# A change to a kernel

A Trainium2 kernel in Tile. Each change is traced through the code before it is run; then its result is given, and at the end why.

## The inputs

From the reference program:

~~~python
D_MODEL = 1024
BATCH = 1
SEQ = 512
DEPTH = 1
DEC_BATCH = 8
DEC_SEQ = 1
PAST_LEN = 4096
PAGE_SIZE = 128
POOL_WINDOWS = (2, 4, 8, 16)
N_POOL_GROUPS = len(POOL_WINDOWS)
POOL_GROUP_DIM = D_MODEL // 8
POOL_DIM = N_POOL_GROUPS * POOL_GROUP_DIM
POOL_STATE = max(POOL_WINDOWS) - 1
SSD_HEAD_DIM = 64
SSD_HEADS = D_MODEL // SSD_HEAD_DIM
SSD_DIM = SSD_HEADS * SSD_HEAD_DIM
SSD_GROUPS = 2
SSD_STATE = 128
SSD_CONV = 4
SSD_CHUNK = 128
CONV_DIM = SSD_DIM + 2 * SSD_GROUPS * SSD_STATE
MIX_DIM = POOL_DIM + SSD_DIM
IN_DIM = POOL_DIM + SSD_DIM + CONV_DIM + SSD_HEADS
FFN_DIM = 2816
EPS = 1e-6
kernel_name = "hymba_pool_ssd_macaron_step"
_drawn_inputs = setup_inputs
def setup_inputs(seed: int = 0) -> dict:
    key = jax.random.key(seed)
    ks = jax.random.split(key, 24)
    f32 = jnp.float32
    nrm = lambda k, shape, s: jax.random.normal(k, shape, f32) * s
    gain = lambda k, shape: 1.0 + 0.05 * jax.random.normal(k, shape, f32)
    dt0 = jnp.exp(jax.random.uniform(ks[13], (DEPTH, SSD_HEADS), f32,
                                     np.log(1e-3).astype(np.float32), np.log(1e-1).astype(np.float32)))
    return {
        "x_prompt": nrm(ks[0], (BATCH, SEQ, D_MODEL), 1.0),
        "x_sample": nrm(ks[1], (DEC_BATCH, DEC_SEQ, D_MODEL), 1.0),
        "state_pool": nrm(ks[2], (DEPTH, DEC_BATCH, POOL_STATE, POOL_DIM), 1.0),
        "state_conv": nrm(ks[3], (DEPTH, DEC_BATCH, SSD_CONV - 1, CONV_DIM), 1.0),
        "state_ssm": nrm(ks[4], (DEPTH, DEC_BATCH, SSD_HEADS, SSD_HEAD_DIM, SSD_STATE), 0.1),
        "ffn1_norm": gain(ks[5], (DEPTH, D_MODEL)),
        "ffn1_w_gate": nrm(ks[6], (DEPTH, D_MODEL, FFN_DIM), D_MODEL ** -0.5),
        "ffn1_w_up": nrm(ks[7], (DEPTH, D_MODEL, FFN_DIM), D_MODEL ** -0.5),
        "ffn1_w_down": nrm(ks[8], (DEPTH, FFN_DIM, D_MODEL), FFN_DIM ** -0.5),
        "mix_norm": gain(ks[9], (DEPTH, D_MODEL)),
        "w_in": nrm(ks[10], (DEPTH, D_MODEL, IN_DIM), D_MODEL ** -0.5),
        "w_pool": nrm(ks[11], (DEPTH, N_POOL_GROUPS, POOL_GROUP_DIM, POOL_GROUP_DIM), POOL_GROUP_DIM ** -0.5),
        "pool_scale": gain(ks[12], (DEPTH, POOL_DIM)),
        "conv_w": nrm(ks[14], (DEPTH, SSD_CONV, CONV_DIM), SSD_CONV ** -0.5),
        "conv_b": nrm(ks[15], (DEPTH, CONV_DIM), 0.01),
        "dt_bias": dt0 + jnp.log(-jnp.expm1(-dt0)),
        "a_log": jnp.log(jax.random.uniform(ks[16], (DEPTH, SSD_HEADS), f32, 1.0, 16.0)),
        "d_skip": gain(ks[17], (DEPTH, SSD_HEADS)),
        "ssd_norm": gain(ks[18], (DEPTH, SSD_DIM)),
        "w_out": nrm(ks[19], (DEPTH, MIX_DIM, D_MODEL), MIX_DIM ** -0.5),
        "ffn2_norm": gain(ks[20], (DEPTH, D_MODEL)),
        "ffn2_w_gate": nrm(ks[21], (DEPTH, D_MODEL, FFN_DIM), D_MODEL ** -0.5),
        "ffn2_w_up": nrm(ks[22], (DEPTH, D_MODEL, FFN_DIM), D_MODEL ** -0.5),
        "ffn2_w_down": nrm(ks[23], (DEPTH, FFN_DIM, D_MODEL), FFN_DIM ** -0.5),
        "final_norm": gain(jax.random.fold_in(key, 99), (D_MODEL,)),
    }
def setup_inputs(seed=0):
    import zlib
    import numpy as np
    out = dict(_drawn_inputs(seed))
    spreads = {}
    factors = {'pool_scale': 3.169, 'conv_b': 3.067, 'd_skip': 2.942, 'ffn2_norm': 3.977}
    for name, (base, spread) in spreads.items():
        noise = np.random.default_rng([zlib.crc32(name.encode()), seed]).standard_normal(out[name].shape)
        drawn = base * np.exp(spread * noise) if base else spread * noise
        out[name] = __import__('jax').numpy.asarray(drawn.astype(out[name].dtype))
    for name, factor in factors.items():
        out[name] = (out[name] * factor).astype(out[name].dtype)
    return out
~~~

## The kernel

This version passes the check below. Parts that the changes do not touch are left out, as marked.

~~~python
from collections import namedtuple
from contextlib import ExitStack, nullcontext
import numpy as np
import concourse.bass as bass
import concourse.tile as tile
from concourse import mybir
from concourse._compat import with_exitstack
F32 = mybir.dt.float32
F32R = mybir.dt.float32r
AF = mybir.ActivationFunctionType
ALU = mybir.AluOpType
PSUM = bass.MemoryType.PSUM
DRAM = bass.MemoryType.DRAM
P = 128
D = 1024
SEQ = 512
NS = 8
NT = SEQ + NS
HB = NT // 2
HALVES = (slice(0, HB), slice(HB, NT))
KD = D // P
FFN = 2816
KF = FFN // P
EPS = 1e-6
NH = 16
CH = 128
NC = SEQ // CH
WINDOWS = (2, 4, 8, 16)
PAST = 15
NX = 8
CHUNKS = (8, 8, 6)
LOW_ON_DVE = ((2, 0), (3, 0), (KF - 1, 1))
ON_ACT = 4
BEHIND_COPY = {1: {4: (2, 7)}, 2: {4: (2, 7), 9: ((0, 3), 1), 11: (10, 1), 20: (19, 1)}}
BEHIND_LOW = (2, 10), *((2, (c, d)) for c in range(2) for d in range(1 - c, 4))
TQ = HB // 4
QUARTERS = slice(0, HB // 2), slice(HB // 2, HB)
STATES = ((1, 1, 1, 1), (6, 17, 19, 20, 21), 4)
OUT_LOW_BY_DMA = ((1, 0), (1, 1))
LOW_BY_DMA = {1: (2, 3, 4, 5, 6), 2: (*range(7), 9, 11)}
CONV_PLAN = (
    "b0 b1 d0 b2 b3 x0 x1 v0 d1 x2 x3 d2 X0 p0 y0 c0 A0 k0 p1 x4 m0 x5 B0 c1 p2 m1 A1 x6 c2 A2 B1 x7 X1 m2 A3"
)
GATE_PLAN = (
    "z0 B2 A4 z1 B3 p3 r2 z2 B4 r2 z3 c3 A5 s2 s2 z4 m3 B5 s2 A6 z5 e0 s2 G0 z6 A7 s2 z7 B6 s2 o0 H0 B7 o1 G1 o2 "
    "o3 g0 g1 H1 g2 g3"
)
LAST_PLAN = "h0 h2 h1 n0 h3 n1 n2 n3"
SAMPLE_U = 3 + SEQ
LU = SAMPLE_U + 4 * NS
SAMPLE_P = PAST + SEQ
LP = SAMPLE_P + 16 * NS
VEC = {}
_o = 0
for _n, _w in (("ffn1_norm", KD), ("mix_norm", KD), ("ffn2_norm", KD), ("final_norm", KD), ("pool_scale", 4),
               ("conv_w", 48), ("conv_b", 12), ("ssd_norm", NX), ("d_skip", NX), ("a_log", NX)):
    VEC[_n] = _o
    _o += _w
NVEC = _o
@with_exitstack
def tile_trunk_step(ctx: ExitStack, tc: tile.TileContext, ins: dict, outs: dict):
    nc = tc.nc
    def pool(name, side, **kw):
        return tc.alloc_tile_pool(name=name, bufs=1, side=side, reuse_waits="tile", **kw)
    cst = ctx.enter_context(tc.tile_pool(name="cst", bufs=1, side="left"))
    act = ctx.enter_context(tc.tile_pool(name="act", bufs=1, side="left"))
    wp = ctx.enter_context(tc.tile_pool(name="wp", bufs=3, side="right"))
    tmp = ctx.enter_context(tc.tile_pool(name="tmp", bufs=2, side="right"))
    dr = ctx.enter_context(tc.tile_pool(name="dr", bufs=1, space=DRAM))
    ps = [None]
    def bank(name):
        return ps[0].tile([P, 512], F32, tag="ps", name=name)
    vx = act.tile([P, NVEC + KD * NT], F32, tag="h", name="h")
    vec = vx[:, :NVEC]
    h = vx[:, NVEC:].rearrange("p (d t) -> p d t", d=KD)
    def v(name, i, n=P):
        return vec[:n, VEC[name] + i : VEC[name] + i + 1]
    ones = cst.tile([P, P], F32, tag="ones", name="ones")
    nc.vector.memset(ones, 1.0)
    eps = cst.tile([P, 1], F32, tag="eps", name="eps")
    nc.vector.memset(eps, EPS)
    def queued(*ins):
        stack = ExitStack()
        for i in ins:
            stack.enter_context(tc.issue_after(i))
        return stack
    raws = wp.tile([P, 2, 2, 1024], F32, tag="raw", bufs=1, name="raw")
    turns = []
    def raw_pair(name):
        if name != "2_2":
            turns.append(name)
        return raws[:, len(turns) % 2]
    half, ends, added = [], [], []
    def raw_tile(name):
        if not half:
            t = raw_pair(name)
            half.extend([t[:, 1], t[:, 0]])
        return half.pop()
    homes, third = [], []
    def w3_tile(tag, dt, name):
        return homes[-1][0].tile([P, 1024], dt, tag=tag, bufs=1, name=name)
    def weight_homes(n, name, hp, nb, tags):
        if hp is wp:
            popped = len(homes) > 1
            hp, nb, tags = homes.pop(0) if popped else homes[0]
            if third and not popped:
                third.append(name)
                if len(third) % 3 == 0:
                    return tuple(t[:, :n] for t in third[0])
        return tuple(hp.tile([P, 1024], F32R, tag=t, bufs=nb, name=f"{t}_{name}")[:, :n] for t in tags)
    def split(src, n, name, hp, nb, tags, then=()):
        hi, lo = weight_homes(n, name, hp, nb, tags)
        h, l = hi, lo
        if len(src.shape) == 3:
            h, l = (t.rearrange("p (j c) -> p j c", j=src.shape[1]) for t in (hi, lo))
        cast = nc.scalar.copy(h, src)
        with queued(*then):
            low = nc.vector.tensor_tensor(out=l, in0=src, in1=h.bitcast(F32), op=ALU.subtract)
        ends[:] = cast.ins, low.ins
        return hi, lo
    def load_unit(src, n, name, then=()):
        raw = raw_tile(name)[:, :n]
        nc.sync.dma_start(out=raw, in_=src)
        return split(raw, n, name, wp, 3, ("whi", "wlo"), then)
    def mm3(ps, whi, wlo, xhi, xlo, start, stop, pin=False, **kw):
        first = nc.tensor.matmul(ps, whi, xhi, start=start, stop=False, **kw)
        if pin:
            tc.keep_in_program_order(first)
        nc.tensor.matmul(ps, whi, xlo, start=False, stop=False, **kw)
        nc.tensor.matmul(ps, wlo, xhi, start=False, stop=stop, **kw)
    def mm_low_last(ps, whi, wlo, xhi, xlo, start, pin=False, **kw):
        for k, w in enumerate(whi):
            for x in (xhi[k], xlo[k]):
                mm = nc.tensor.matmul(ps, w, x, start=start, stop=False, **kw)
                if pin:
                    tc.keep_in_program_order(mm)
                start = pin = False
        for k, w in enumerate(wlo):
            nc.tensor.matmul(ps, w, xhi[k], start=False, stop=k == len(wlo) - 1, **kw)
    def ws(w, k, m=P):
        return w[:, k * m : (k + 1) * m]
    def stat(name):
        return (act.tile([P, NT], F32, tag="acc", name=f"acc_{name}"),
                act.tile([P, NT], F32, tag="r", name=f"r_{name}"))
    def new_x(xp, name):
        xh = xp.tile([P, KD, NT], F32R, tag="xa", bufs=2, name=f"xh_{name}")
        xl = xp.tile([P, KD, NT], F32R, tag="xa", bufs=2, name=f"xl_{name}")
        return xh, xl, *stat(name)
    def prep(nx, norm, d, hs, name):
        xh, xl, acc, _ = nx
        g = v(norm, d)
        nc.scalar.activation(out=xh[:, d, hs], in_=h[:, d, hs], func=AF.Copy, scale=g)
        nc.vector.scalar_tensor_tensor(out=xl[:, d, hs], in0=h[:, d, hs], scalar=g, in1=xh[:, d, hs].bitcast(F32),
                                       op0=ALU.mult, op1=ALU.subtract)
        sumsq(acc, d, hs, name)
    def sumsq(acc, d, hs, name):
        n = hs.stop - hs.start
        if d == 0:
            nc.scalar.activation(out=acc[:, hs], in_=h[:, d, hs], func=AF.Square)
        else:
            sq = tmp.tile([P, HB], F32, tag="ta", name=f"sq_{name}_{d}")
            nc.scalar.activation(out=sq[:, :n], in_=h[:, d, hs], func=AF.Square)
            added[:] = [nc.vector.tensor_tensor(out=acc[:, hs], in0=acc[:, hs], in1=sq[:, :n], op=ALU.add).ins]
    def squares(nx, wx, d, name, home=None):
        if d == 0:
            nc.scalar.activation(out=nx[2], in_=h[:, d], func=AF.Square)
            return
        sq = home
        if home is None:
            sq = wx.tile([P, 2, HB], F32, tag="ac", bufs=3, name=f"sq_{name}_{d}").rearrange("p b t -> p (b t)")
        square = nc.scalar.activation(out=sq, in_=h[:, d], func=AF.Square)
        add = nc.vector.tensor_tensor(out=nx[2], in0=nx[2], in1=sq, op=ALU.add)
        return square.ins, add.ins
    def rstd(r, acc, hs, width, name, pin=False):
        ps = bank(f"psr_{name}")[:, : hs.stop - hs.start]
        for k, sq in enumerate(acc):
            mm = nc.tensor.matmul(ps, ones, sq, start=k == 0, stop=k == len(acc) - 1)
            if pin:
                tc.keep_in_program_order(mm)
        root = nc.scalar.activation(out=r[:, hs], in_=ps, func=AF.Sqrt, bias=eps, scale=1.0 / width)
        recip = nc.vector.reciprocal(out=r[:, hs], in_=r[:, hs])
        return root.ins, recip.ins
    def rstds(nx, name, pin=False):
        for b, hs in enumerate(HALVES):
            ends = rstd(nx[3], [nx[2][:, hs]], hs, D, f"{name}{b}", pin)
        return ends
    def new_xt(xp, name):
        return (xp.tile([P, KD // 2, 7, HB], F32R, tag="xth", name=f"xth_{name}"),
                xp.tile([P, KD // 2, 7, HB], F32R, tag="xtl", name=f"xtl_{name}"), *stat(name))
    def scaled(cell, norm, j, name, halves=False):
        xg = cell(f"xg_{name}{j}")
        for d, out in ((j, xg[:, 0::3]), (j + KD // 2, xg[:, 1:3])):
            hd = h[:, d].rearrange("p (b t) -> p b t", b=2)
            for s in (slice(0, 1), slice(1, 2)) if halves else (slice(0, 2),):
                nc.scalar.activation(out=out[:, s], in_=hd[:, s], func=AF.Copy, scale=v(norm, d))
        return xg
    def sums4(xg, xd):
        nc.vector.tensor_tensor(out=xd[:, 0:2], in0=xg[:, 0::2], in1=xg[:, 3:4].to_broadcast([P, 2, HB]),
                                op=ALU.subtract)
        nc.vector.scalar_tensor_tensor(out=xd[:, 2], in0=xd[:, 1], scalar=-1.0, in1=xg[:, 0], op0=ALU.mult,
                                       op1=ALU.subtract)
        return nc.vector.scalar_tensor_tensor(out=xd[:, 3], in0=xd[:, 2], scalar=-1.0, in1=xg[:, 1], op0=ALU.mult,
                                              op1=ALU.subtract)
    def part_by_dma(hi, lo, s, home):
        nc.scalar.copy(hi, s)
        nc.scalar.activation(out=lo, in_=hi.bitcast(F32), func=AF.Copy, scale=-1.0)
        nc.gpsimd.dma_start(out=lo, in_=home, accum_op=ALU.add)
    def part(hi, lo, s):
        cast = nc.scalar.copy(hi, s)
        low = nc.vector.tensor_tensor(out=lo, in0=s, in1=hi.bitcast(F32), op=ALU.subtract)
        return cast.ins, low.ins
    def prep_pair(nx, cell, xg, j, name, late=None):
        xth, xtl, _, _ = nx
        xd = cell(f"xd_{name}{j}")
        last = sums4(xg, xd)
        def parts(s, t):
            return part(xth[:, j, t], xtl[:, j, t], s)
        first = parts(xg[:, 0:3], slice(0, 3))
        if late is not None:
            late.append(lambda: parts(xd, slice(3, 7)))
            return None
        return last.ins, *parts(xd, slice(3, 7)), *first
    Down = namedtuple("Down", "c d")
    class Ffn:
        def __init__(self, nx, i, wx, gp, direct):
            self.nx, self.i, self.wx, self.gp, self.direct = nx, i, wx, gp, direct
            self.states, self.qs = iter(()), None
            self.whole = (2,) if i == 1 else (1, 2)
            self.folded = CHUNKS[0] + CHUNKS[1]
            self.copies = {}
            self.dram, self.gs, self.pairs, self.few, self.later, self.held = {}, {}, {}, [], [], {}
            self.w, self.A, self.BE, self.ac, self.g, self.tg, self.raw, self.banks, self.behind, self.plain_kept = (
                {} for _ in range(10)
            )
        def plain_load(self, f, j=None, us=(0, 1), queue=nc.sync):
            if f not in self.raw:
                self.raw[f] = raw_pair(f"{self.i}_{f}")
            src = ins[f"w{self.i}gu"]
            for u in us:
                if j is None:
                    nc.sync.dma_start(out=self.raw[f][:, u], in_=src[2 * f + u])
                    continue
                q = (t.rearrange("p (q c) -> p q c", q=2)[:, :, j * P : j * P + P]
                     for t in (self.raw[f][:, u], src[2 * f + u]))
                queue.dma_start(out=next(q), in_=next(q))
        def parts_plain(self, f, w, x3, j):
            self.plain_banks(f, (0, 1))
            for u in range(2):
                for q in range(2):
                    wh, wl = (t[:, 2 * u + q, j * P : j * P + P] for t in w)
                    for b, slot in enumerate(((0, 1), (3, 2))):
                        xh, xl = x3 if slot[q] == 3 else (t[:, j, slot[q]] for t in self.nx[:2])
                        mm3(self.banks[f, u][b][:, :HB], wh, wl, xh, xl, j == q == 0, False, skip_group_check=True)
        def plain(self, f, xg, j, us=(0, 1), pin=False):
            self.plain_banks(f, us)
            for u in us:
                for q in range(2):
                    for b, slot in enumerate(((0, 1), (3, 2))):
                        mm = nc.tensor.matmul(self.banks[f, u][b][:, :HB], ws(self.raw[f][:, u], j + 4 * q),
                                              xg[:, slot[q]], start=j == q == 0, stop=j == 3 and q == 1,
                                              skip_group_check=True)
                        if pin and q == b == 0:
                            tc.keep_in_program_order(mm)
        def plain_banks(self, f, us):
            for u in us:
                if (f, u) not in self.banks:
                    n = f"P{self.i}_{f}{u}"
                    if f == 1 and u == 0:
                        bs = [ps[0].tile([P, 512], F32, tag="A", bufs=2, name=f"{n}{b}") for b in range(2)]
                    else:
                        t = ps[0].tile([P, 2, 512], F32, tag="BE", bufs=2, name=n)
                        bs = [t[:, 0], t[:, 1], t]
                    self.banks[f, u] = bs
        def keep(self, f, us):
            for u in us:
                t = self.plain_kept[f, u] = self.gate_home(f) if u == 0 else self.wx.tile(
                    [P, 2, HB], F32, tag="ac", bufs=3, name=f"ac{self.i}_{f}")
                bs = self.banks[f, u]
                if len(bs) == 3:
                    copied = nc.scalar.copy(t, bs[2][:, :, :HB])
                else:
                    for b in range(2):
                        copied = nc.scalar.copy(t[:, b], bs[b][:, :HB])
            return copied.ins
        def gate_home(self, f):
            if f % 2 == 0:
                if f not in self.pairs:
                    self.pairs[f] = self.wx.tile([P, 4, HB], F32, tag="gq", name=f"gq{self.i}_{f}")
                return self.pairs[f][:, 0::3]
            return self.pairs[f - 1][:, 1:3]
        def new_gs(self, name):
            return self.gp.tile([P, 2, 7, HB], F32R, tag="gs", bufs=4, name=name)
        def cells(self, name):
            t = self.new_gs(name).rearrange("p a s t -> p (a s) t")
            return [t[:, 4 * k : 4 * k + 4] for k in (2, 1, 0)]
# ... lines 296 to 315 left out
        def plain_out(self, f):
            tg = self.plain_kept[f, 0]
            scaled = nc.vector.tensor_tensor(out=tg, in0=tg, in1=self.nx[3].rearrange("p (b t) -> p b t", b=2),
                                             op=ALU.mult)
            nc.scalar.activation(out=tg, in_=tg, func=AF.Silu)
            up = self.plain_kept[f, 1] if (f, 1) in self.plain_kept else self.banks[f, 1][2][:, :, :HB]
            nc.vector.scalar_tensor_tensor(out=tg, in0=up, scalar=-1.0, in1=tg, op0=ALU.mult, op1=ALU.mult)
            if f and self.i == 1:
                self.later.append(lambda: self.keep_g(f, tg))
            else:
                self.keep_g(f, tg)
            return scaled.ins
        def load(self, f, first, then, by_dma):
# ... lines 329 to 339 left out
            with queued(*first):
                if (f, 0) not in LOW_ON_DVE or (i, f) == (2, 2):
                    d1 = weight_homes(1024, f"{n}a", wp, 3, ("whi", "wlo"))
                    hi, lo = d1
                    n2 = 512 if isinstance(f, int) or f.d == 3 else 0
                    with queued(*self.ahead(f)):
                        nc.scalar.copy(hi, raw[:, 0])
                    nc.scalar.activation(out=lo[:, n2:], in_=hi[:, n2:].bitcast(F32), func=AF.Copy, scale=-1.0)
                    nc.gpsimd.dma_start(out=lo[:, n2:], in_=drams[0][:, n2:], accum_op=ALU.add)
                    if n2:
                        nc.vector.tensor_tensor(out=lo[:, :n2], in0=raw[:, 0, :n2], in1=hi[:, :n2].bitcast(F32), op=ALU.subtract)
                else:
                    d1 = split(raw[:, 0], 1024, f"{n}a", wp, 3, ("whi", "wlo"))
            with queued(*then, *(ends if by_dma and i == 1 else ())):
                self.sums(f, n, src, raw, d1, by_dma)
        def ahead(self, f):
            at = BEHIND_COPY[self.i].get(f)
            return () if at is None else (self.copies[at],)
        def sums(self, f, n, src, raw, d1, by_dma):
            i, wx = self.i, self.wx
            s1 = wx.tile([P, 2, 512], F32, tag="sw", bufs=3 - i, name=f"s1_{n}")
            s2 = wx.tile([P, 2, 512], F32, tag="sw", bufs=2, name=f"s2_{n}") if i == 1 else None
# ... lines 362 to 385 left out
            s1 = s1.rearrange(flat)
            if len(s2.shape) == 3 or i == 1:
                s2 = s2.rearrange(flat)
            with tc.high_priority() if by_dma else nullcontext():
# ... lines 390 to 400 left out
        def quarter(self, f):
            src = self.held[f]
            n = f"{self.i}_{f}b"
            if self.qs is None:
                hi, lo = (self.wx.tile([P, 512], F32R, tag=t, name=f"{t}_{n}") for t in ("qhi", "qlo"))
# ... lines 406 to 415 left out
        def product(self, f, p):
            js = range(KD // 2)
            if f not in self.A:
                self.load(f, *self.behind.get(f, ((), (), False)))
                n = f"{self.i}_{f}"
                self.A[f] = ps[0].tile([P, 512], F32, tag="A", bufs=2, name=f"A{n}")
                self.BE[f] = ps[0].tile([P, 2, 512], F32, tag="BE", bufs=2, name=f"BE{n}")
                self.ac[f] = [self.wx.tile([P, 2, HB], F32, tag="ac", bufs=3, name=f"ac{n}_{q}") for q in range(2)]
            if p != 1 and 4 not in self.w[f]:
                self.quarter(f)
            slot, dst, opens = {1: (0, 0, True), 2: (1, 1, True), 5: (3, 2, True), 6: (5, 0, False),
                                3: (2, 2, False), 7: (4, 0, False), 4: (6, 0, False)}[p]
            opens = opens and (p != 2 or f in self.whole)
            out = self.A[f] if dst == 0 else self.BE[f][:, dst - 1]
            (whi, wlo), k = self.w[f][p]
# ... lines 431 to 436 left out
            wh, wl = ([ws(w, k[j]) for j in js] for w in (whi, wlo))
            pin = self.i == 1 or f != 1
            if self.i == 2:
                mm_low_last(out[:, :HB], wh, wl, *xs, opens, pin, skip_group_check=True)
# ... lines 441 to 453 left out
        def sum(self, f):
            be, a = self.BE[f][:, :, :HB], self.ac[f][0]
            s = slice(0, 2) if f in self.whole else slice(1, 2)
            nc.vector.tensor_tensor(out=be[:, s], in0=be[:, s], in1=a[:, s], op=ALU.add)
            return be
# ... lines 459 to 486 left out
        def close(self, f):
            if not isinstance(f, int):
                r = self.nx[3].rearrange("p (b t) -> p b t", b=2)
                hd = h[:, 2 * f.d + 1].rearrange("p (b t) -> p b t", b=2)
                c = self.ac[f][1]
                nc.vector.scalar_tensor_tensor(out=c[:, 0], in0=self.A[f][:, :HB], scalar=0.5, in1=r[:, 0],
                                               op0=ALU.mult, op1=ALU.mult)
                nc.vector.tensor_tensor(out=hd, in0=c, in1=hd, op=ALU.add)
                return
            first, out = self.silu(f)
            nc.vector.tensor_tensor(out=out[:, 0], in0=self.A[f][:, :HB], in1=first, op=ALU.mult)
            self.keep_g(f, out)
        def scales(self, pin=False):
            return rstds(self.nx, f"f{self.i}", pin)
# ... lines 501 to 530 left out
        def down(self, c, lo, hi, after):
            n = hi - lo
            banks, units = {}, {}
            def part(d, ks):
                if d not in units:
                    with queued(*(self.closed if after is not None and d == 2 else ())):
                        units[d] = load_unit(ins[f"w{self.i}d"][d, :, lo * P : hi * P], n * P, f"{self.i}d{d}_{c}")
                    n1 = f"dn{self.i}_{d}_{c}"
                    if after is not None and d == 2:
                        banks[d] = [bank(f"{n1}{b}")[:, :HB] for b in range(2)]
                    else:
                        t = ps[0].tile([P, 2, 512], F32, tag="BE", bufs=2, name=n1)
# ... lines 543 to 548 left out
            def done(d):
                t = self.wx.tile([P, 2, HB], F32, tag="ac", bufs=3, name=f"td{self.i}_{d}_{c}")
# ... lines 551 to 573 left out
        def down_by_half(self, c, lo, after, wd):
            n = KF - lo
            banks, units = {}, []
            for d in range(KD):
# ... lines 578 to 586 left out
                hi, lw = (wd.tile([P, n * P], F32R, tag=t, bufs=KD - 4, name=f"{t}_{name}") for t in ("dhi", "dlo"))
# ... lines 588 to 590 left out
            def part(d, b, ks):
                if (d, b) not in banks:
                    if b == 0 and d in (2, 3):
                        banks[d, b] = bank(f"dh{self.i}_{d}{b}")
                    elif d % 2:
                        banks[d, b] = ps[0].tile([P, 512], F32, tag="A", bufs=2, name=f"dh{self.i}_{d}{b}")
                    else:
                        t = ps[0].tile([P, 2, 512], F32, tag="BE", bufs=2, name=f"dh{self.i}_{d}{b}")
# ... lines 599 to 604 left out
            def done(d, b):
                hs = HALVES[b]
                t = self.wx.tile([P, 2, HB], F32, tag="ac", bufs=3, name=f"th{self.i}_{d}{b}")[:, 0]
                for c in QUARTERS if (d, b) == (KD - 1, 1) else (slice(0, HB),):
                    cs = slice(hs.start + c.start, hs.start + c.stop)
                    nc.vector.scalar_tensor_tensor(out=t[:, c], in0=banks[d, b][:, c], scalar=-0.5, in1=self.nx[3][:, cs],
                                                   op0=ALU.mult, op1=ALU.mult)
                    nc.vector.tensor_tensor(out=h[:, d, cs], in0=t[:, c], in1=h[:, d, cs], op=ALU.add)
                after(d, b, hs)
# ... lines 614 to 619 left out
    def ffn_psum(name):
        ps[0] = tc.alloc_tile_pool(name=name, bufs=2, space=PSUM, reuse_waits="tile")
# ... lines 622 to 632 left out
    def cell1(name):
        return room.pop().bitcast(F32)
# ... lines 635 to 637 left out
    def x_load(d):
        q = slice(NVEC + d * NT if d else 0, NVEC + (d + 1) * NT)
        nc.sync.dma_start(out=vx[:, q], in_=ins["x"][:, q])
    for j in range(KD // 2):
        x_load(j)
        ffn1.plain_load(0, j, (0,), nc.sync if j else nc.scalar)
        ffn1.plain_load(0, j, (1,))
        x_load(j + KD // 2)
        ffn1.plain_load(1, j, (0,))
        with tc.high_priority():
            xg1.append(scaled(cell1, "ffn1_norm", j, "f1", not j))
# ... lines 649 to 658 left out
        for k in ((0,), (1,), (), (2, 3))[j]:
            with queued(*squared) if k == 2 else nullcontext():
                prep_pair(nx1, cell1, xg1[k], k, "f1", late if k > 1 else None)
    ffn1.plain_load(1, us=(1,))
    with tc.high_priority():
        with queued(root):
# ... lines 665 to 677 left out
    def before1():
        xt1.release()
        w3 = pool("w3", "left")
        homes[:] = [*homes * 2, (w3, 2, ("whi", "wlo"))]
        third.append([w3_tile(t, F32R, t) for t in ("thi", "tlo")])
        xa.append(pool("xa", "left"))
    def after1(d, b, hs):
        if not nx2:
            nx2.append(new_x(xa[0], "mx"))
        prep(nx2[0], "mix_norm", d, hs, f"mx{d}{b}")
    ffn1.stream(before1, after1)
    g1.release()
    wx1.release()
    ps[0].release()
    f2 = {}
    def open_f2():
        ps[0].release()
        ffn_psum("ppf2")
        f2["wx"], f2["xt"] = pool("wx2", "right"), pool("xt2", "right")
        f2["xg"] = pool("xg2", "right")
        f2["ffn"] = Ffn(new_xt(f2["xt"], "f2"), 2, f2["wx"], None, 1)
    def cell2(name):
        return f2["xg"].tile([P, 4, HB], F32, tag="g", bufs=4, name=name)
    def fin(d, b, hs):
        nx = f2["ffn"].nx
        if b:
            with tc.high_priority():
                squares(nx, f2["wx"], d, "f2")
        j = d - KD // 2
        if j >= 0 and b:
            f2[j] = scaled(cell2, "ffn2_norm", j, "f2")
    def weight_parts(cast, low):
        src = f2["ffn"].raw[0].rearrange("p u (q c) -> p (u q) c", q=2)[:, :, : 2 * P]
        hi, lo = (f2["xg"].tile([P, 4, 2 * P], F32R, tag=t, name=t) for t in ("w0h", "w0l"))
        with queued(cast):
            nc.scalar.copy(hi, src)
        with queued(low):
            nc.vector.tensor_tensor(out=lo, in0=src, in1=hi.bitcast(F32), op=ALU.subtract)
        f2["w0"] = hi, lo
    def fill(j):
        ffn, last = f2["ffn"], j == KD // 2 - 1
        if not j:
            ffn.plain_load(0)
        if j < 2:
            ends = prep_pair(ffn.nx, cell2, f2[j], j, "f2")
            if not j:
                weight_parts(*ends[3:])
            x3 = [tmp.tile([P, HB], F32R, tag="ta", name=f"{t}{j}") for t in ("x3h", "x3l")]
            part(*x3, f2[j][:, 3])
            ffn.parts_plain(0, f2["w0"], x3, j)
            return
        ffn.plain(0, f2[j], j)
        if last:
            with tc.high_priority():
                ffn.keep(0, (0,))
        f2["ends"] = prep_pair(ffn.nx, cell2, f2[j], j, "f2")
        if last:
            with tc.high_priority(), tc.issue_after(f2["ends"][1]):
                f2["copied"] = f2["ffn"].keep(0, (1,))
    ps[0] = tc.alloc_tile_pool(name="ppm", bufs=8, space=PSUM, reuse_waits="tile")
    mixer(tc, ins, outs, dict(locals()))
    f2["xg"].release()
    xa[0].release()
    f2["ffn"].qs = w3_tile("thi", F32R, "qs"), w3_tile("tlo", F32, "room")
    third.clear()
    g2 = f2["ffn"].gp = pool("g2", "left")
    f2["ffn"].states = f2["states"](f2["ffn"].qs[1])
    with tc.high_priority():
        with queued(f2["copied"], f2["ends"][2]):
            f2["ffn"].scales()
        f2["ffn"].behind[2] = (f2["ends"][0],), (f2["ffn"].plain_out(0),), True
    last = act.tile([P, NT], F32, tag="acc", name="acc_last")
    res = []
    def before2():
        f2["xt"].release()
        f2["hg"] = pool("hg", "right")
        res.append(f2["hg"].tile([P, KD, NT], F32, tag="hg", name="hg"))
        res.append(f2["hg"].tile([P, HB], F32, tag="rl", name="r_last"))
        res.append(f2["hg"].tile([TQ, 4], F32, tag="rt", name="r_tok"))
        res.append(f2["hg"].tile([TQ, TQ], F32, tag="idt", name="idt"))
        nc.sync.dma_start(out=res[3], in_=ins["ident"][:TQ, :TQ])
        return f2["hg"]
    todo, late = [], []
    def square(d, cs):
        late.append(tmp.tile([P, HB], F32, tag="ta", name=f"sq_last{d}{cs.start}")[:, : cs.stop - cs.start])
        nc.scalar.activation(out=late[-1], in_=h[:, d, cs], func=AF.Square)
# ... lines 764 to 782 left out
    def finish(b):
# ... lines 784 to 803 left out
        def inverse(q):
            tc.keep_in_program_order(nc.vector.reciprocal(out=rl[:, q], in_=rl[:, q]))
        def out(d, n):
            tc.keep_in_program_order(
                nc.vector.tensor_tensor(out=hg[:, d : d + n, hs], in0=hg[:, d : d + n, hs],
                                        in1=factor.unsqueeze(1).to_broadcast([P, n, HB]), op=ALU.mult))
            nc.sync.dma_start(out=outs["y"][:, d : d + n, hs], in_=hg[:, d : d + n, hs])
        if not b:
            todo.extend([lambda q=q: inverse(q) for q in QUARTERS])
        spans = [(1, 2), (3, 2), (5, 2), (7, 1)] if b else [(2, 2), (4, 2), (6, 2)]
        todo.extend([lambda s=s: out(*s) for s in [(0, 2 - b), *spans]])
        return root and root.ins
    f2["ffn"].stream(before2, after2)
    for p in (ps[0], g2, homes[0][0], f2["hg"], f2["wx"]):
        p.release()
def mixer(tc, ins, outs, e):
# ... lines 820 to 828 left out
    ident = mp.tile([P, P], F32, tag="ident", name="ident")
    nc.sync.dma_start(out=ident, in_=ins["ident"])
    tri = mp.tile([P, P], F32, tag="tri", name="tri")
    nc.sync.dma_start(out=tri, in_=ins["tri"])
    sel = mp.tile([P, NH], F32, tag="sel", name="sel")
    for g in range(4):
        nc.sync.dma_start(out=sel[32 * g : 32 * g + 32], in_=ins["sel"][:32])
    rcnt = mp.tile([P, PAST], F32, tag="rcnt", name="rcnt")
    nc.sync.dma_start(out=rcnt, in_=ins["rcnt"])
    hv = mp.tile([P, 2, NH], F32, tag="hv", name="hv")
    nc.sync.dma_start(out=hv, in_=ins["hv"])
    spool = mp.tile([P, 4, NS, PAST], F32, tag="spool", name="spool")
    nc.sync.dma_start(out=spool, in_=ins["state_pool"])
    sconv = mp.tile([P, 12, NS, 3], F32, tag="sconv", name="sconv")
    nc.sync.dma_start(out=sconv, in_=ins["state_conv"])
    X = mp.tile([P, NX, NT], F32, tag="X", name="X")
    BC = mp.tile([P, 4, NT], F32, tag="BC", name="BC")
    npp = mp.tile([P, 4, PAST], F32, tag="npp", name="npp")
    ncp = mp.tile([P, 12, 3], F32, tag="ncp", name="ncp")
    def inproj(src, name):
        wh, wl = load_unit(src, D, f"in{name}", squared if name == "bc1" else ())
        bs = [bank(f"in{name}{b}") for b in range(2)]
        for b, hs in enumerate(HALVES):
            if b and name == "bc0":
                step_scale()
            for k in range(KD):
                mm3(bs[b][:, :HB], ws(wh, k), ws(wl, k), xh[:, k, hs], xl[:, k, hs], k == 0, k == KD - 1)
        return bs
    def evac(bs, buf, off, soff, sstep):
        nb = SEQ - HB
        nc.vector.tensor_tensor(out=buf[:, off : off + HB], in0=bs[0][:, :HB], in1=r[:, :HB], op=ALU.mult)
        nc.vector.tensor_tensor(out=buf[:, off + HB : off + SEQ], in0=bs[1][:, :nb], in1=r[:, HB:SEQ], op=ALU.mult)
        nc.vector.tensor_tensor(out=buf[:, soff : soff + sstep * (NS - 1) + 1 : sstep], in0=bs[1][:, nb:HB],
                                in1=r[:, SEQ:NT], op=ALU.mult)
# ... lines 863 to 870 left out
    dv = mp.tile([P, NT], F32, tag="h0", bufs=4, name="dv")
    def step_scale():
        for b, hs in enumerate(HALVES):
            for k in range(KD):
                g = slice(32 * (k % 4), 32 * (k % 4) + 32)
                mm = nc.tensor.matmul(dtb[b][g, :HB], w32[:, k], h[:, k, hs], start=k < 4, stop=k >= 4,
                                      skip_group_check=True)
                tc.keep_in_program_order(mm)
        rstds(nx2[0], "mx", True)
        for b, hs in enumerate(HALVES):
            nc.vector.tensor_tensor(out=dv[:, hs], in0=dtb[b][:, :HB], in1=r[:, hs], op=ALU.mult)
    tok = mp.tile([P, 2, NC + 1, NH], F32, tag="tok", name="tok")
    scr_dt = dr.tile([NH, NS], F32, name="scr_dt")
    scr_acs = dr.tile([NC * NH, CH], F32, name="scr_acs")
    shp = [P, NC + 1, NH]
    def token_dt():
# ... lines 887 to 890 left out
        v_, e_, s_, q_ = (mp.tile(shp, F32, tag=f"dt{n}", name=f"dt_{n}") for n in "vesq")
# ... lines 892 to 898 left out
        am = mp.tile([P, NH], F32, tag="am", name="am")
# ... lines 900 to 909 left out
        dta = mp.tile([P, NC, NH], F32, tag="dta", name="dta")
        nc.vector.tensor_tensor(out=dta, in0=dt[:, :NC], in1=am.unsqueeze(1).to_broadcast([P, NC, NH]), op=ALU.mult)
        return dta
    def token_acs(dta):
        ps = bank("psacs")
        nc.tensor.matmul(ps[:, : NC * NH], tri, dta.rearrange("p c h -> p (c h)"), start=True, stop=True)
        nc.tensor.transpose(ps[:NH, 128 : 128 + NS], tok[:NS, 0, NC], ident[:NS, :NS])
        nc.scalar.activation(out=tok[:, 1, :NC], in_=ps[:, : NC * NH].rearrange("p (c h) -> p c h", c=NC),
                             func=AF.Copy, scale=-1.0)
        dts = mp.tile([NH, NS], F32, tag="dts", name="dts")
        nc.scalar.copy(dts, ps[:NH, 128 : 128 + NS])
        nc.sync.dma_start(out=scr_dt, in_=dts)
    def head_acs():
        ps = bank("psah")
        nc.tensor.transpose(ps[: NC * NH, :CH], tok[:, 1, :NC].rearrange("p c h -> p (c h)"), ident)
        ach = mp.tile([NC * NH, CH], F32, tag="ach", name="ach")
        nc.scalar.copy(ach, ps[: NC * NH, :CH])
        nc.sync.dma_start(out=scr_acs, in_=ach)
    def conv(i, bs, dst):
        U = cv[0].tile([P, LP], F32, tag="cu", bufs=6, name=f"U{i}")
        A = cv[0].tile([P, LP], F32, tag="cu", bufs=6, name=f"A{i}")
# ... lines 931 to 935 left out
        def w(j):
            return v("conv_w", 4 * i + j)
# ... lines 938 to 946 left out
    cv, held, zbox = [None], {}, []
    catp = mp.tile([P, 2, 4, NT], F32R, tag="catp", name="catp")
    wph = mp.tile([P, NT], F32R, tag="wph", name="wph")[:, :512]
    wpo = mp.tile([P, 512], F32R, tag="wpo", name="wpo")
    def pool_weights():
        wpl = raw_tile("wpl")[:, :512]
        nc.sync.dma_start(out=wpl, in_=ins["w_pool"])
        nc.scalar.copy(wph, wpl)
        nc.vector.tensor_tensor(out=wpo, in0=wpl, in1=wph.bitcast(F32), op=ALU.subtract)
    def pooling(g):
# ... lines 957 to 961 left out
        else:
            homes = [cv[0].tile([P, LP], F32, tag="cu", bufs=6, name=f"PU{g}")]
        U = homes[0]
# ... lines 965 to 969 left out
        while step < w:
            if zbox:
                nxt = homes[2 if cur is homes[1] else 1]
            else:
                nxt = cv[0].tile([P, LP], F32, tag="cu", bufs=6, name=f"PW{g}_{step}")
# ... lines 975 to 983 left out
        def centre():
            for q in (slice(PAST + w - 1, PAST + SEQ), sx):
                nc.vector.scalar_tensor_tensor(out=cur[:, q], in0=cur[:, q], scalar=1.0 / w, in1=U[:, q],
                                               op0=ALU.mult, op1=ALU.subtract)
            for q, t in ((slice(PAST, PAST + SEQ), slice(0, SEQ)), (sx, slice(SEQ, NT))):
                nc.scalar.copy(catp[:, 0, g, t], cur[:, q])
                low = nc.vector.tensor_tensor(out=catp[:, 1, g, t], in0=cur[:, q], in1=catp[:, 0, g, t].bitcast(F32),
                                              op=ALU.subtract)
                held.setdefault("catp", []).append(low.ins)
        def mix():
            for b, hs in enumerate(HALVES):
                ps = bank(f"pm{g}{b}")
                mm3(ps[:, :HB], ws(wph, g), ws(wpo, g), catp[:, 0, g, hs], catp[:, 1, g, hs], True, True)
                sc = v("pool_scale", g)
                nc.scalar.activation(out=catp[:, 0, g, hs], in_=ps[:, :HB], func=AF.Copy, scale=sc)
                nc.vector.scalar_tensor_tensor(out=catp[:, 1, g, hs], in0=ps[:, :HB], scalar=sc,
                                               in1=catp[:, 0, g, hs].bitcast(F32), op0=ALU.mult, op1=ALU.subtract)
        return centre, mix
    sdt = mp.tile([P, NX, NS], F32, tag="sdt", name="sdt")
    sdec = cst.tile([P, NX, NS], F32, tag="sdec", name="sdec")
    sxdt = cst.tile([P, NX, NS], F32, tag="sxdt", name="sxdt")
    ysm = mp.tile([P, NX, NS], F32, tag="ysm", name="ysm")
    sbc = mp.tile([P, 2, NS], F32, tag="sbc", name="sbc")
    junk = act.tile([P, NT], F32, tag="acc", name="junk")[:, :P]
    scr_bc = dr.tile([NS, 512], F32, name="scr_bc")
    def rows_bc(b, a, g):
        return scr_bc.rearrange("b (a g n) -> b a g n", a=2, g=2)[b, a, g].unsqueeze(0).to_broadcast([P, P])
    def sample_decay():
        for j in range(2):
            nc.sync.dma_start(
                out=sdt[64 * j : 64 * j + 64],
                in_=scr_dt.rearrange("(q j) t -> j q t", j=2)[j].unsqueeze(0).to_broadcast([64, NX, NS]))
    def sample_exp():
        aexp = mp.tile([P, NX], F32, tag="aexp", name="aexp")
        tc.keep_in_program_order(nc.scalar.activation(out=aexp, in_=vec[:, VEC["a_log"] : VEC["a_log"] + NX], func=AF.Exp))
        nc.vector.tensor_tensor(out=sdec, in0=sdt, in1=aexp.unsqueeze(2).to_broadcast([P, NX, NS]), op=ALU.mult)
        nc.scalar.activation(out=sdec, in_=sdec, func=AF.Exp, scale=-1.0)
    def sample_bc():
        bcs = bank("bcs")
        for j in range(4):
            nc.tensor.transpose(bcs[:NS, j * P : (j + 1) * P], BC[:, j, SEQ:NT], ident)
        bct = mp.tile([NS, 512], F32, tag="h0", bufs=4, name="bct")
        nc.scalar.copy(bct, bcs[:NS, :])
        nc.sync.dma_start(out=scr_bc, in_=bct)
        dots = bank("dots")[:, : 2 * NS]
        nc.vector.tensor_tensor(out=sbc, in0=BC[:, 0:2, SEQ:NT], in1=BC[:, 2:4, SEQ:NT], op=ALU.mult)
        nc.tensor.matmul(dots, ones, sbc.rearrange("p g b -> p (g b)"), start=True, stop=True)
        nc.scalar.copy(sbc, dots.rearrange("p (g b) -> p g b", g=2))
    def sample_x(g):
        gs = slice(4 * g, 4 * g + 4)
        nc.vector.tensor_tensor(out=sxdt[:, gs], in0=sdt[:, gs], in1=X[:, gs, SEQ:NT], op=ALU.mult)
    def sample(b, g, reduce):
        cb = tmp.tile([P, HB], F32, tag="ta", name=f"cb{b}{g}")[:, :P]
        nc.sync.dma_start(out=cb, in_=rows_bc(b, 1, g))
        h0 = mp.tile([P, 4, P], F32, tag="h0", bufs=4, name=f"h0_{b}{g}")
        nc.sync.dma_start(out=h0, in_=ins["state_ssm"][:, b, 4 * g : 4 * g + 4])
        tc.keep_in_program_order(
            nc.vector.tensor_tensor(out=h0, in0=h0, in1=cb.unsqueeze(1).to_broadcast([P, 4, P]), op=ALU.mult))
        if reduce:
            tc.keep_in_program_order(
                nc.vector.tensor_reduce(out=ysm[:, 4 * g : 4 * g + 4, b], in_=h0, axis=mybir.AxisListType.X, op=ALU.add))
            return
        for q in range(4):
            tc.keep_in_program_order(
                nc.scalar.activation(out=junk, in_=h0[:, q], func=AF.Copy,
                                     accum_out=ysm[:, 4 * g + q, b : b + 1]))
    def sample_y(g):
        gs = slice(4 * g, 4 * g + 4)
        xb = mp.tile([P, 4, NS], F32, tag="xb", name=f"xb{g}")
        nc.vector.tensor_tensor(out=xb, in0=sxdt[:, gs], in1=sbc[:, g : g + 1].to_broadcast([P, 4, NS]), op=ALU.mult)
        nc.vector.tensor_tensor(out=ysm[:, gs], in0=ysm[:, gs], in1=sdec[:, gs], op=ALU.mult)
        nc.vector.tensor_tensor(out=ysm[:, gs], in0=ysm[:, gs], in1=xb, op=ALU.add)
    f2 = e["f2"]
    def new_states(room):
        spare = [room.rearrange("p (a q n) -> p a q n", a=2, q=4)] * 2
        def load(b, g):
            if "hg" in f2:
                br = f2["hg"].tile([P, P], F32, tag="br", bufs=3, name=f"br{b}{g}")
                hs = f2["hg"].tile([P, 4, P], F32, tag="hs", bufs=3, name=f"hs{b}{g}")
            else:
                br = tmp.tile([P, HB], F32, tag="ta", name=f"br{b}{g}")[:, :P]
                hs = spare[g][:, b % 2]
            tc.keep_in_program_order(nc.gpsimd.dma_start(out=br, in_=rows_bc(b, 0, g)))
            tc.keep_in_program_order(nc.gpsimd.dma_start(out=hs, in_=ins["state_ssm"][:, b, 4 * g : 4 * g + 4]))
            return br, hs
        todo = [(b, g) for g in range(2) for b in range(NS)]
        ahead = []
        for i, (b, g) in enumerate(todo):
# ... lines 1072 to 1077 left out
            if "hg" in f2:
                o = f2["hg"].tile([P, 4, P], F32, tag="so", bufs=2, name=f"so{b}{g}")
# ... lines 1080 to 1091 left out
    hst = mp.tile([P, 2, 512], F32, tag="hst", name="hst")
    pair = {}
    def ssd_a(c, g):
# ... lines 1095 to 1098 left out
        bt = mp.tile([P, P], F32, tag="bt", bufs=3, name=f"bt{c}{g}")
        nc.scalar.copy(bt, pb[:, :P])
        scm = mp.tile([P, P], F32, tag="scm", bufs=3, name=f"scm{c}{g}")
# ... lines 1102 to 1105 left out
        ab = mp.tile([P, 8, P], F32, tag="ab", bufs=3, name=f"ab{c}{g}")
# ... lines 1107 to 1109 left out
        we = mp.tile([P, 8], F32, tag="we", bufs=2, name=f"we{c}{g}")
        nc.gpsimd.tensor_tensor(out=we, in0=ab[:, :, CH - 1], in1=atc, op=ALU.subtract)
        nc.scalar.activation(out=we, in_=we, func=AF.Exp)
        E = cd = None
        if c > 0:
            E = mp.tile([P, 4, P], F32, tag="E", bufs=2, name=f"E{c}{g}")
            for j in range(2):
                nc.scalar.activation(out=E[64 * j : 64 * j + 64], in_=ab[64 * j : 64 * j + 64, j::2, :], func=AF.Exp)
            cd = mp.tile([P, 8], F32, tag="cd", bufs=2, name=f"cd{c}{g}")
            nc.scalar.activation(out=cd, in_=ab[:, :, CH - 1], func=AF.Exp)
        G = ab
# ... lines 1121 to 1128 left out
        xdt = mp.tile([P, 8, 64], F32, tag="xdt", bufs=2, name=f"xdt{c}{g}")
        nc.vector.tensor_tensor(out=xdt, in0=px.rearrange("p (a b) -> p a b", a=8),
                                in1=dtc.unsqueeze(2).to_broadcast([P, 8, 64]), op=ALU.mult)
        xw = mp.tile([P, 8, 64], F32, tag="xw", bufs=2, name=f"xw{c}{g}")
# ... lines 1133 to 1143 left out
                                 start=True, stop=True)
        pst = bank(f"pst{c}{g}")
        nc.tensor.matmul(pst, bt, xw.rearrange("p a b -> p (a b)"), start=True, stop=True)
        yd = bank(f"yd{c}{g}")
        for q in range(8):
            nc.tensor.matmul(yd[64 * (q % 2) : 64 * (q % 2) + 64, (q // 2) * P : (q // 2 + 1) * P], xdt[:, q],
                             G[:, q], start=True, stop=True)
        if c == 0:
            nc.scalar.copy(hst[:, g], pst)
        else:
            hv8 = hst[:, g].rearrange("p (a b) -> p a b", a=8)
            nc.gpsimd.tensor_tensor(out=hv8, in0=hv8, in1=cd.unsqueeze(2).to_broadcast([P, 8, 64]), op=ALU.mult)
            nc.vector.tensor_tensor(out=hst[:, g], in0=pst, in1=hst[:, g], op=ALU.add)
        yr = yd.rearrange("p (q l) -> p q l", q=4)
        if c > 0:
            nc.vector.tensor_tensor(out=E, in0=yo.rearrange("p (q l) -> p q l", q=4), in1=E, op=ALU.mult)
            nc.vector.tensor_tensor(out=E, in0=yr, in1=E, op=ALU.add)
            yr = E
        for q in range(4):
            nc.vector.scalar_tensor_tensor(out=X[:, 4 * g + q, cs], in0=X[:, 4 * g + q, cs],
                                           scalar=v("d_skip", 4 * g + q), in1=yr[:, q], op0=ALU.mult, op1=ALU.add)
    def zproj(j):
        if not zbox:
            zbox.append(cv[0].tile([P, NX, NT], F32, tag="zs", name="zs"))
        bs = inproj(ins["w_in"][16 + j], f"z{j}")
        for b, hs in enumerate(HALVES):
            nc.vector.tensor_tensor(out=zbox[0][:, j, hs], in0=bs[b][:, :HB], in1=r[:, hs], op=ALU.mult)
    def wout(cat, j, d2, fin=None):
        src, name = ins["w_out"][j, d2], f"wo{j}{d2}"
        if (j, d2) in OUT_LOW_BY_DMA:
            raw = raw_tile(name)
            nc.sync.dma_start(out=raw, in_=src)
            wh, wl = e["weight_homes"](1024, name, wp, 3, ("whi", "wlo"))
            e["part_by_dma"](wh, wl, raw, src)
        else:
            wh, wl = load_unit(src, 1024, name, (*behind.get((j, d2), ()), *rows[-5:-4]) if (j, d2) == (2, 2)
                               else behind.get((j, d2), ()))
        for d in (2 * d2, 2 * d2 + 1):
            for b, hs in enumerate(HALVES):
                if d != 1 or j != 2:
                    ps = bank(f"wo{j}_{d}{b}")
                else:
                    ps = e["ps"][0].tile([P, 512], F32, tag="A", bufs=2, name=f"wo{j}_{d}{b}")
                i = range((d % 2) * 4, (d % 2) * 4 + 4)
                mm_low_last(ps[:, :HB], *([ws(w, k) for k in i] for w in (wh, wl)),
                            *([cat[:, q, k, hs] for k in range(4)] for q in range(2)), True)
                rows.append(nc.vector.tensor_tensor(out=h[:, d, hs], in0=ps[:, :HB], in1=h[:, d, hs], op=ALU.add).ins)
                if fin is not None:
                    fin(d, b, hs)
    cats, behind, rows = {}, {}, []
    def gate(g):
        zs = zbox[0]
        gs = slice(4 * g, 4 * g + 4)
        sample_y(g)
        with tc.issue_after(held["exp"].ins):
            nc.scalar.activation(out=zs[:, gs], in_=zs[:, gs], func=AF.Silu)
        for q in range(4):
            i = 4 * g + q
            nc.vector.scalar_tensor_tensor(out=X[:, i, SEQ:NT], in0=X[:, i, SEQ:NT], scalar=v("d_skip", i),
                                           in1=ysm[:, i], op0=ALU.mult, op1=ALU.add)
            nc.vector.tensor_tensor(out=zs[:, i], in0=X[:, i], in1=zs[:, i], op=ALU.mult)
    def gate_out(g):
        zs = zbox[0]
        ry = mp.tile([P, NT], F32, tag="wph", name=f"yr{g}")
        for q in range(4):
            nc.scalar.activation(out=X[:, 4 * g + q], in_=zs[:, 4 * g + q], func=AF.Square)
        for n in (2, 1):
            sq = X[:, 4 * g : 4 * g + n]
            nc.vector.tensor_tensor(out=sq, in0=sq, in1=X[:, 4 * g + n : 4 * g + 2 * n], op=ALU.add)
        for b, hs in enumerate(HALVES):
            ends = rstd(ry, [X[:, 4 * g, hs]], hs, 512, f"y{g}{b}")
        lows = []
        cat = cats[g] = xa.tile([P, 2, 4, NT], F32R, tag="xa", bufs=2, name=f"catg{g}")
        for q in range(4):
            i = 4 * g + q
            gn = v("ssd_norm", i)
            nc.vector.tensor_tensor(out=zs[:, i], in0=zs[:, i], in1=ry, op=ALU.mult)
            nc.scalar.activation(out=cat[:, 0, q], in_=zs[:, i], func=AF.Copy, scale=gn)
            low = nc.vector.scalar_tensor_tensor(out=cat[:, 1, q], in0=zs[:, i], scalar=gn,
                                                 in1=cat[:, 0, q].bitcast(F32), op0=ALU.mult, op1=ALU.subtract)
            lows.append(low.ins)
        if g:
            behind.update({(2, 0): (ends[1],), (2, 2): (lows[-1],)})
    smp = [(b, g) for g in range(2) for b in range(NS)]
    def samples(n, reduce=False):
        for _ in range(n):
            sample(*smp.pop(0), reduce)
    pooled, box = [], {}
    def ssd(c):
        return c % NC, c // NC
    def outs_a():
        nc.sync.dma_start(out=outs["ncp"], in_=ncp)
        nc.sync.dma_start(out=outs["ncs"], in_=sconv)
        nc.sync.dma_start(out=outs["npp"], in_=npp)
        nc.sync.dma_start(out=outs["nps"], in_=spool)
    stages = {
        "b": lambda j: conv(8 + j, inproj(ins["w_in"][j], f"bc{j}"), BC[:, j]),
        "x": lambda j: conv(j, inproj(ins["w_in"][4 + j], f"x{j}"), X[:, j]),
        "d": lambda j: box.update(dta=token_dt()) if j == 0 else (token_acs(box["dta"]), sample_decay()) if j == 1 else head_acs(),
        "v": lambda j: pool_weights(),
        "y": lambda j: sample_bc(),
        "k": lambda j: sample_exp(),
        "X": sample_x,
        "p": lambda j: pooled.append(pooling(j)),
        "c": lambda j: pooled[j][0](),
        "m": lambda j: pooled[j][1](),
        "s": samples,
        "r": lambda n: samples(n, True),
        "A": lambda j: ssd_a(*ssd(j)),
        "B": lambda j: ssd_b(*ssd(j)),
        "z": zproj,
        "o": lambda j: wout(catp, 0, j),
        "G": gate,
        "H": gate_out,
        "g": lambda j: wout(cats[0], 1, j),
        "h": lambda j: wout(cats[1], 2, j, fin),
        "n": fill,
        "e": lambda j: outs_a(),
    }
    def run(plan):
        for t in plan.split():
            stages[t[0]](int(t[1:]))
    cv[0] = pool("cv", "right")
    run(CONV_PLAN)
    cv[0].release()
    cv[0] = pool("cz", "right")
    run(GATE_PLAN)
    nc.sync.dma_start(out=outs["nsp"], in_=hst.rearrange("p g n -> p (g n)"))
    cv[0].release()
    mp.release()
    open_f2()
    run(LAST_PLAN)
def _feat(a):
    n = a.shape[-1] // P
    return np.moveaxis(a.reshape(*a.shape[:-1], n, P), (-1, -2), (0, 1))
def _units(w):
    k, m = w.shape
    return np.ascontiguousarray(w.reshape(k // P, P, m // P, P).transpose(2, 1, 0, 3).reshape(m // P, P, k))
def _layout(i):
    c = np.ascontiguousarray
    a = {}
    x = np.concatenate([i["x_prompt"][0], i["x_sample"][:, 0]], axis=0)
    x = _feat(x).reshape(P, KD * NT)
    for n in (1, 2):
        g, u = _units(i[f"ffn{n}_w_gate"][0]), _units(i[f"ffn{n}_w_up"][0])
        a[f"w{n}gu"] = c(np.stack([g, u], axis=1).reshape(2 * KF, P, D))
        a[f"w{n}d"] = _units(i[f"ffn{n}_w_down"][0])
    w = i["w_in"][0]
    pool, z, xs, bc, dt = np.split(w, [512, 1536, 2560, 3072], axis=1)
    a["w_in"] = _units(np.concatenate([bc, xs, pool, z], axis=1))
    a["w_dt"] = c(dt.reshape(KD, P, NH).transpose(1, 0, 2))
    wo = i["w_out"][0].reshape(3, 4, P, 4, 2, P)
    a["w_out"] = c(wo.transpose(0, 3, 2, 4, 1, 5).reshape(3, 4, P, 1024))
    a["w_pool"] = c(i["w_pool"][0].transpose(1, 0, 2).reshape(P, 512))
    cols = []
    for n in VEC:
# ... lines 1300 to 1318 left out
_OUTS = {"y": (P, KD, NT), "npp": (P, 4, PAST), "ncp": (P, 12, 3), "nsp": (P, D), "nps": (P, 4, NS, PAST),
         "ncs": (P, 12, NS, 3), "nss": (P, NS, NX, P)}
def kernel(**inputs):
# ... lines 1322 to 1325 left out
    ins = {n[3:]: nc.dram_tensor(n, a.shape, mybir.dt.from_np(a.dtype), kind="ExternalInput").ap()
           for n, a in arrays.items()}
    outs = {n: nc.dram_tensor(f"out_{n}", s, F32, kind="ExternalOutput").ap() for n, s in _OUTS.items()}
# ... lines 1329 to 1332 left out
    def rows(t):
        t = np.moveaxis(t, (1, 0), (-2, -1))
        return np.ascontiguousarray(t.reshape(*t.shape[:-2], -1))
# ... lines 1336 to 1347 left out
~~~

## The check

Each version is built for the chip and then run in the instruction-level simulator with its race detector on. The run must end, and the outputs must be finite and agree with the reference within bounds. A version can fail by a data race, a semaphore race, a deadlock, NaN or inf, wrong values, a read of memory that it has not written, or a refusal by the build. The simulator fills memory that was never written with NaN and refuses most reads of bytes that still belong to an earlier tile. Tile gives a tile its slot at its first write; tiles of one tag take their slots in the order in which the code first writes them, while other ready work may be reordered; a deadlock over slots is found when the kernel is built.

## Change 1, to the kernel above

~~~diff
--- before.py
+++ after.py
@@ -45,7 +45,7 @@
     "z0 B2 A4 z1 B3 p3 r2 z2 B4 r2 z3 c3 A5 s2 s2 z4 m3 B5 s2 A6 z5 e0 s2 G0 z6 A7 s2 z7 B6 s2 o0 H0 B7 o1 G1 o2 "
     "o3 g0 g1 H1 g2 g3"
 )
-LAST_PLAN = "h0 h2 h1 n0 h3 n1 n2 n3"
+LAST_PLAN = "h0 h2 h1 l0 h3 n0 n1 n2 n3"
 SAMPLE_U = 3 + SEQ
 LU = SAMPLE_U + 4 * NS
 SAMPLE_P = PAST + SEQ
@@ -716,8 +716,6 @@
         f2["w0"] = hi, lo
     def fill(j):
         ffn, last = f2["ffn"], j == KD // 2 - 1
-        if not j:
-            ffn.plain_load(0)
         if j < 2:
             ends = prep_pair(ffn.nx, cell2, f2[j], j, "f2")
             if not j:
@@ -1257,6 +1255,7 @@
         "H": gate_out,
         "g": lambda j: wout(cats[0], 1, j),
         "h": lambda j: wout(cats[1], 2, j, fin),
+        "l": lambda j: e["f2"]["ffn"].plain_load(j),
         "n": fill,
         "e": lambda j: outs_a(),
     }
~~~

### Trace

1. The diff, hunk by hunk.
 - `LAST_PLAN` becomes `h0 h2 h1 l0 h3 n0 n1 n2 n3`. Stage `n0` moves behind `h3`, and a new stage `l0` takes its old position.
 - `fill` loses `ffn.plain_load(0)`, which wrote one pair of the `raws` tile.
 - `stages` gains `"l"`, which calls `plain_load(j)` on `e["f2"]["ffn"]`.
 - Touched by the new order: the raw pairs, the `xg2` tag `g` (`bufs=4`), tmp tag `ta`, and PSUM tag `BE`.

2. Does the new name resolve? `f2` is a dict made before `mixer`, and `e` holds that same object. `open_f2()` sets `f2["ffn"]` before `run(LAST_PLAN)`. `run` splits `l0` into stage `l` and `int("0")`, so `plain_load(0)` runs with `j=None` and issues two DMAs, `self.raw[f][:, u]` from `src[2 * f + u]` for u = 0 and 1. The name resolves and the shapes are those of the removed call.

3. Does the raw alternation shift? `raw_pair` counts `turns`, and `raw_tile` takes a pair a half at a time. The sequence of takers was h0, h2, h1, the pair for `2_0`, h3. It is now h0, h2, h1, the pair from `l0`, h3, so the parity is identical. `h3` takes either a half left over from the pair before `2_0` or a half of the pair after it; both are the other pair. `weight_parts` reads `f2["ffn"].raw[0]` in `n0`, after `l0` has written it. Nothing is lost here.

4. Are the inputs of `n0` written? `fin` runs `f2[j] = scaled(...)` for d = 4..7 at b = 1. `h2` covers d = 4 and 5, giving `f2[0]` and `f2[1]`; `h3` covers d = 6 and 7, giving `f2[2]` and `f2[3]`. The sources h[j] and h[j+4] come from h0, h2, h1 and h3, all coded earlier. The values exist; what remains is where they live.

5. Does tag `g` have room? `cell2` returns `f2["xg"].tile([P, 4, HB], F32, tag="g", bufs=4, name=name)`, and both `scaled` (xg) and `prep_pair` (xd) draw from it. First writes in the earlier order:
 - h2: xg0, xg1 (two slots).
 - n0: xd0 (third).
 - h3: xg2 (fourth), then xg3, which needs a release. xg0's readers, `sums4`, `parts(xg[:, 0:3], ...)` and `part(*x3, f2[j][:, 3])`, are all in n0 and need no further slot, so xg0 can be freed.
 
 First writes in the new order:
 - h2: xg0, xg1.
 - h3: xg2, xg3. All four slots are taken.
 - n0: xd0 is the fifth tile and needs a release.

6. Which of the four can be released before xd0 is written? The first write of xd0 is the first instruction of `sums4`: `out=xd[:, 0:2], in0=xg[:, 0::2], in1=xg[:, 3:4]...`. It reads xg0, so xg0 stays live until that instruction has run. The same instruction therefore holds a reader's claim on one slot while waiting for a slot.
 - xg1 is read by `sums4` of n1, which writes xd1, a tile of the same tag that comes after xd0.
 - xg2 is read by `ffn.plain(0, f2[j], j)` and by `sums4` of n2, which writes xd2, later again.
 - xg3 likewise waits for xd3 in n3.
 
 Tiles of one tag are first written in code order, so xd1, xd2 and xd3 cannot overtake xd0. No slot comes free, and each release depends on an instruction that needs a slot.

7. Could reordering help? The scheduler may move other ready work, but xg2 and xg3 precede xd0 in the tag's first-write order. No other tag-`g` tile exists in `xg2`; `w0h` and `w0l` use their own tags. The circle holds on every schedule.

8. Remaining places. `x3` takes two `ta` tiles, read by `parts_plain` in the same stage. `plain_banks(0, ...)` takes two `BE` tiles; `h3` uses the default `ps` tag for d = 6 and 7, so the move adds no contention between those tags. The bodies of `stream` and `part` in `down` are left out and do not bear on this point.

9. Weighing. The raw-pair move is sound. The slot circle on tag `g` is certain: four xg tiles fill four slots before xd0, whose writer reads one of them. It should be met first, as a slot deadlock found when the kernel is built, before any value is computed.

Verdict before the run: it deadlocks (chance of passing: 3 in 100).

### Result

The version deadlocked.

~~~text
DeadlockException: Deadlock detected!
Tile xd_f20_7524 (needed by I-7525, InstTensorTensor from kernel.py::198) is waiting for a slot of tag 'g' of pool 'xg2' (bufs=4); all of that tag's slots are held by xg_f20_7345, xg_f21_7379, xg_f22_7487, xg_f23_7521.
Tile shi_2_2c_7777 (needed by I-7779, InstTensorCopy from kernel.py::116) is waiting for a slot of tag 'shi' of pool 'wx2' (bufs=2); all of that tag's slots are held by shi_2_1c_7669, shi_2_1d_7673.
Tile s1_2_3_7902 (needed by I-7903, InstTensorTensor from kernel.py::381) is waiting for a slot of tag 'sw' of pool 'wx2' (bufs=1); all of that tag's slots are held by s1_2_2_7771.
If the tiles on a line above must be live at the same time, raise bufs= for their tag or give some of them another tag.
  line 1328, in kernel: with tile.TileContext(nc, schedule_with_timeline_sim=True) as tc:
~~~

## Trying a fix

Steps 5 to 7 of the trace found this fault. `xd_f20` is the fifth tile of tag `g` (bufs=4), held by `xg_f20` to `xg_f23`; its writer, I-7525 at kernel.py::198, is the first instruction of `sums4`, which reads `xg_f20`. The repair must give `xd_f20` another slot; in `xa`, that of `catg0` is idle after `g3`.

~~~diff
--- before.py
+++ after.py
@@ -698,4 +698,6 @@
         f2["ffn"] = Ffn(new_xt(f2["xt"], "f2"), 2, f2["wx"], None, 1)
     def cell2(name):
+        if name == "xd_f20":
+            return xa[0].tile([P, 4, HB], F32, tag="xa", bufs=2, name=name)
         return f2["xg"].tile([P, 4, HB], F32, tag="g", bufs=4, name=name)
     def fin(d, b, hs):
~~~

`xd_f20` now waits only for `catg0`, whose readers end in `g3`; then n0 releases `xg_f20`, n1 releases `xg_f21`, and xd1 to xd3 follow. The `xa` slot already holds 4160 words per partition against 1040 needed, so no space is added. The pool is still open, and `g2` reuses its bytes only after xd0's readers. The `shi` and `sw` lines are likely consequences. A dependency through left-out lines is the remaining risk, a moderate one. Chance of passing: 84 in 100.

The patched version passed the check.

The run confirms that one more slot for `xd0` lets the build finish, and no second fault showed. It does not test the patched version on a chip or the room for a fifth `g` slot. The patch cures the fault and keeps `l0` and the late `n0`, but the `xa` slot stays in use longer. "The repair must give `xd_f20` another slot" is too strong: moving one xg tile to another home would also free one.

## Why change 1 failed

The rule comes from the check's statement: tiles of one tag are first written in code order, so a later tile cannot pass one that waits. A held slot comes free only when its holder's last use, here a read, has run. Before the change, `n0` stood before `h3`: xd0 was the third tile of its tag and xg2 the fourth, and a slot could come free for xg3 once the readers of xg0 in `n0` had run.

On a chip. The build stops while the instructions are being ordered, so no program exists and nothing reaches a chip.

The trace in hindsight. The forecast of a deadlock was right, and step 6 decided it: the instruction that needs a slot is itself a reader of a holder. Steps 5 and 7 hold as well.

The trace did not foresee the `shi` and `sw` lines. They went away in the patched version, which gave only `xd0` another home, so they were work stuck behind it. That version keeps the `l0` position, and its pass agrees with step 3 on the raw pairs.

To carry over. When a stage moves past another that allocates from the same tag, list that tag's first writes in the new code order. Check that, when the slots are full, there is some holder none of whose readers itself needs a later slot of that tag, or waits for an instruction that does.
